# Two GLA output-gate projections move from the key-scoring phase into the value loop, with the key pages spread over ten fillers instead of twelve

A Trainium2 kernel in raw Bass, reviewed for correctness before it was run.

## The reference

~~~python
import math
import jax, jax.numpy as jnp
from jax import lax
import numpy as np
D_MODEL = 1024
BATCH = 1
SEQ = 512
DEPTH = 2
DEC_BATCH = 8
DEC_SEQ = 1
PAST_LEN = 4096
PAGE_SIZE = 128
MLA_HEADS = 8
Q_RANK = 384
KV_RANK = 256
NOPE_DIM = 64
ROPE_DIM = 32
V_DIM = 64
MLA_WIDTH = MLA_HEADS * V_DIM
ROPE_THETA = 10000.0
Q_BLOCK = 128
GMLP_GROUPS = 8
GMLP_CHUNK = 128
GMLP_WIDTH = 512
GMLP_GDIM = GMLP_WIDTH // GMLP_GROUPS
GLA_HEADS = 4
GLA_DK = 64
GLA_DV = 128
GLA_KW = GLA_HEADS * GLA_DK
GLA_VW = GLA_HEADS * GLA_DV
GLA_GATE_RANK = 16
GLA_TAU = 16.0
GLA_CHUNK = 64
N_BRANCH = 3
D_FF = ((8 * D_MODEL // 3 + 255) // 256) * 256
IN_SPLITS = (Q_RANK, KV_RANK, ROPE_DIM, GMLP_WIDTH, GMLP_WIDTH, GLA_KW, GLA_KW, GLA_VW,
             GLA_GATE_RANK, GLA_VW, N_BRANCH * D_MODEL)
D_IN = sum(IN_SPLITS)
kernel_name = 'hybrid_mla_gmlp_gla_decoder_step'
def rmsnorm(x, g, eps=1e-6):
    xf = x.astype(jnp.float32)
    y = xf * lax.rsqrt(jnp.mean(xf * xf, axis=-1, keepdims=True) + eps)
    return (y * g.astype(jnp.float32)).astype(x.dtype)
def layernorm(x, g, b, eps=1e-5):
    xf = x.astype(jnp.float32)
    mu = jnp.mean(xf, axis=-1, keepdims=True)
    xc = xf - mu
    var = jnp.mean(xc * xc, axis=-1, keepdims=True)
    return (xc * lax.rsqrt(var + eps) * g.astype(jnp.float32) + b.astype(jnp.float32)).astype(x.dtype)
def rope(x, pos):
    half = ROPE_DIM // 2
    inv = jnp.power(ROPE_THETA, -jnp.arange(half, dtype=jnp.float32) * 2.0 / ROPE_DIM)
    ang = pos[:, None] * inv[None, :]
    cos = jnp.cos(ang)[None, :, None, :]
    sin = jnp.sin(ang)[None, :, None, :]
    xf = x.astype(jnp.float32)
    x1, x2 = xf[..., :half], xf[..., half:]
    return jnp.concatenate([x1 * cos - x2 * sin, x2 * cos + x1 * sin], axis=-1).astype(x.dtype)
def split_in(z):
    idx = np.cumsum(IN_SPLITS)[:-1].tolist()
    return jnp.split(z, idx, axis=-1)
def mixer_front(x, pos, p):
    b, t = x.shape[:2]
    h = rmsnorm(x, p['g_mix'])
    cq, ckv, kr, u, v, gq, gk, gv, ga, gg, gate = split_in(h @ p['w_in'])
    cq = rmsnorm(cq, p['g_q'])
    q = jnp.einsum('btr,rhd->bthd', cq, p['w_uq'])
    q_nope = q[..., :NOPE_DIM]
    q_rope = rope(q[..., NOPE_DIM:], pos)
    ckv = rmsnorm(ckv, p['g_kv'])
    kr = rope(kr[:, :, None, :], pos)[:, :, 0, :]
    gq = gq.reshape(b, t, GLA_HEADS, GLA_DK) * (GLA_DK ** -0.5)
    gk = gk.reshape(b, t, GLA_HEADS, GLA_DK)
    gv = gv.reshape(b, t, GLA_HEADS, GLA_DV)
    a = ga @ p['w_a2'] + p['b_a']
    logf = (jax.nn.log_sigmoid(a.astype(jnp.float32)) / GLA_TAU).reshape(b, t, GLA_HEADS, GLA_DK)
    return dict(q_nope=q_nope, q_rope=q_rope, ckv=ckv, kr=kr, u=u, v=v,
                gq=gq, gk=gk, gv=gv, logf=logf, gg=gg, gate=gate)
def mla_prompt_attn(q_nope, q_rope, ckv, kr, w_uk, w_uv):
    b, s = q_nope.shape[:2]
    nb = s // Q_BLOCK
    k_nope = jnp.einsum('bsr,rhd->bshd', ckv, w_uk)
    v = jnp.einsum('bsr,rhd->bshd', ckv, w_uv)
    scale = (NOPE_DIM + ROPE_DIM) ** -0.5
    qn = q_nope.reshape(b, nb, Q_BLOCK, MLA_HEADS, NOPE_DIM).swapaxes(0, 1)
    qr = q_rope.reshape(b, nb, Q_BLOCK, MLA_HEADS, ROPE_DIM).swapaxes(0, 1)
    kpos = jnp.arange(s)
    def block(args):
        i, qn_b, qr_b = args
        sc = (jnp.einsum('bqhd,bshd->bhqs', qn_b, k_nope)
              + jnp.einsum('bqhd,bsd->bhqs', qr_b, kr)).astype(jnp.float32) * scale
        qpos = i * Q_BLOCK + jnp.arange(Q_BLOCK)
        mask = kpos[None, :] <= qpos[:, None]
        sc = jnp.where(mask[None, None], sc, -jnp.inf)
        pr = jax.nn.softmax(sc, axis=-1).astype(v.dtype)
        return jnp.einsum('bhqs,bshd->bqhd', pr, v)
    o = lax.map(block, (jnp.arange(nb), qn, qr))
    return o.swapaxes(0, 1).reshape(b, s, MLA_WIDTH)
def mla_sample_attn(q_nope, q_rope, ckv_new, kr_new, ckv_past, kr_past, w_uk, w_uv):
    b, t = q_nope.shape[:2]
    npast = ckv_past.shape[1]
    scale = (NOPE_DIM + ROPE_DIM) ** -0.5
    q_lat = jnp.einsum('bthd,rhd->bthr', q_nope, w_uk)
    s_past = (jnp.einsum('bthr,bsr->bhts', q_lat, ckv_past)
              + jnp.einsum('bthd,bsd->bhts', q_rope, kr_past))
    s_new = (jnp.einsum('bthr,bsr->bhts', q_lat, ckv_new)
             + jnp.einsum('bthd,bsd->bhts', q_rope, kr_new))
    sc = jnp.concatenate([s_past, s_new], axis=-1).astype(jnp.float32) * scale
    causal = jnp.arange(t)[None, :] <= jnp.arange(t)[:, None]
    mask = jnp.concatenate([jnp.ones((t, npast), bool), causal], axis=1)
    sc = jnp.where(mask[None, None], sc, -jnp.inf)
    pr = jax.nn.softmax(sc, axis=-1).astype(ckv_past.dtype)
    o_lat = (jnp.einsum('bhts,bsr->bthr', pr[..., :npast], ckv_past)
             + jnp.einsum('bhts,bsr->bthr', pr[..., npast:], ckv_new))
    o = jnp.einsum('bthr,rhd->bthd', o_lat, w_uv)
    return o.reshape(b, t, MLA_WIDTH)
def gmlp_mix(u, v, p):
    v = layernorm(v, p['g_v'], p['b_v'])
    b, t = v.shape[:2]
    c = min(t, GMLP_CHUNK)
    n = t // c
    vg = v.reshape(b, n, c, GMLP_GROUPS, GMLP_GDIM)
    tri = jnp.tril(jnp.ones((c, c), bool))
    ws = jnp.where(tri[None], p['w_s'][:, :c, :c], 0.0).astype(v.dtype)
    mixed = jnp.einsum('gts,bnsgd->bntgd', ws, vg) + p['b_s'][:, :c].T[None, None, :, :, None]
    return u * mixed.reshape(b, t, GMLP_WIDTH), v
def gla_chunked(q, k, v, logf):
    b, t = q.shape[:2]
    c = GLA_CHUNK
    n = t // c
    def to_chunks(z):
        return z.astype(jnp.float32).reshape(b, n, c, *z.shape[2:]).swapaxes(0, 1)
    tri = jnp.tril(jnp.ones((c, c), bool))[None, :, :, None, None]
    def step(S, inp):
        qi, ki, vi, fi = inp
        bcum = jnp.cumsum(fi, axis=1)
        diff = jnp.where(tri, bcum[:, :, None] - bcum[:, None, :], -jnp.inf)
        A = jnp.sum(qi[:, :, None] * ki[:, None] * jnp.exp(diff), axis=-1)
        o = (jnp.einsum('btsh,bshv->bthv', A, vi)
             + jnp.einsum('bthk,bhkv->bthv', qi * jnp.exp(bcum), S))
        blast = bcum[:, -1]
        S = (jnp.exp(blast)[..., None] * S
             + jnp.einsum('bshk,bshv->bhkv', ki * jnp.exp(blast[:, None] - bcum), vi))
        return S, o
    S0 = jnp.zeros((b, GLA_HEADS, GLA_DK, GLA_DV), jnp.float32)
    S, o = lax.scan(step, S0, (to_chunks(q), to_chunks(k), to_chunks(v), to_chunks(logf)))
    return o.swapaxes(0, 1).reshape(b, t, GLA_HEADS, GLA_DV).astype(v.dtype), S
def gla_recurrent(q, k, v, logf, S0):
    def step(S, inp):
        qt, kt, vt, ft = inp
        S = jnp.exp(ft)[..., None] * S + kt[..., :, None] * vt[..., None, :]
        return S, jnp.einsum('bhk,bhkv->bhv', qt, S)
    xs = tuple(z.astype(jnp.float32).swapaxes(0, 1) for z in (q, k, v, logf))
    S, o = lax.scan(step, S0.astype(jnp.float32), xs)
    return o.swapaxes(0, 1).astype(v.dtype), S
def gla_out(o, gg, g_gla):
    b, t = o.shape[:2]
    return rmsnorm(o, g_gla).reshape(b, t, GLA_VW) * jax.nn.silu(gg)
def merge_and_ffn(x, h_a, h_b, h_c, gate, p):
    b, t = x.shape[:2]
    gates = jax.nn.sigmoid(gate.astype(jnp.float32)).astype(x.dtype).reshape(b, t, N_BRANCH, D_MODEL)
    mix = (gates[:, :, 0] * (h_a @ p['w_pa'])
           + gates[:, :, 1] * (h_b @ p['w_pb'])
           + gates[:, :, 2] * (h_c @ p['w_pc']))
    x = x + mix @ p['w_o']
    gt, up = jnp.split(rmsnorm(x, p['g_ffn']) @ p['w_gu'], 2, axis=-1)
    return x + (jax.nn.silu(gt) * up) @ p['w_down']
def setup_inputs(seed: int = 0) -> dict:
    key = jax.random.key(seed)
    ks = jax.random.split(key, 32)
    f32 = jnp.float32
    n_pages = PAST_LEN // PAGE_SIZE
    n_used = DEC_BATCH * n_pages
    n_pool = (5 * n_used + 3) // 4
    def nrm(k, shape, scale):
        return jax.random.normal(k, shape, f32) * scale
    def gain(k, shape):
        return 1.0 + 0.05 * jax.random.normal(k, shape, f32)
    page_table = jax.random.permutation(ks[5], n_pool)[:n_used].reshape(DEC_BATCH, n_pages).astype(jnp.int32)
    return {
        'x_prompt': nrm(ks[0], (BATCH, SEQ, D_MODEL), 1.0),
        'x_sample': nrm(ks[1], (DEC_BATCH, DEC_SEQ, D_MODEL), 1.0),
        'cache_ckv': nrm(ks[2], (DEPTH, n_pool, PAGE_SIZE, KV_RANK), 1.0),
        'cache_krope': nrm(ks[3], (DEPTH, n_pool, PAGE_SIZE, ROPE_DIM), 1.0),
        'state_gla': nrm(ks[4], (DEPTH, DEC_BATCH, GLA_HEADS, GLA_DK, GLA_DV), 1.0),
        'page_table': page_table,
        'g_mix': gain(ks[6], (DEPTH, D_MODEL)),
        'w_in': nrm(ks[7], (DEPTH, D_MODEL, D_IN), D_MODEL ** -0.5),
        'g_q': gain(ks[8], (DEPTH, Q_RANK)),
        'w_uq': nrm(ks[9], (DEPTH, Q_RANK, MLA_HEADS, NOPE_DIM + ROPE_DIM), Q_RANK ** -0.5),
        'g_kv': gain(ks[10], (DEPTH, KV_RANK)),
        'w_uk': nrm(ks[11], (DEPTH, KV_RANK, MLA_HEADS, NOPE_DIM), KV_RANK ** -0.5),
        'w_uv': nrm(ks[12], (DEPTH, KV_RANK, MLA_HEADS, V_DIM), KV_RANK ** -0.5),
        'g_v': gain(ks[13], (DEPTH, GMLP_WIDTH)),
        'b_v': nrm(ks[14], (DEPTH, GMLP_WIDTH), 0.02),
        'w_s': nrm(ks[15], (DEPTH, GMLP_GROUPS, GMLP_CHUNK, GMLP_CHUNK), GMLP_CHUNK ** -0.5),
        'b_s': 1.0 + nrm(ks[16], (DEPTH, GMLP_GROUPS, GMLP_CHUNK), 0.1),
        'w_a2': nrm(ks[17], (DEPTH, GLA_GATE_RANK, GLA_KW), GLA_GATE_RANK ** -0.5),
        'b_a': nrm(ks[18], (DEPTH, GLA_KW), 0.1),
        'g_gla': gain(ks[19], (DEPTH, GLA_DV)),
        'w_pa': nrm(ks[20], (DEPTH, MLA_WIDTH, D_MODEL), MLA_WIDTH ** -0.5),
        'w_pb': nrm(ks[21], (DEPTH, GMLP_WIDTH, D_MODEL), GMLP_WIDTH ** -0.5),
        'w_pc': nrm(ks[22], (DEPTH, GLA_VW, D_MODEL), GLA_VW ** -0.5),
        'w_o': nrm(ks[23], (DEPTH, D_MODEL, D_MODEL), D_MODEL ** -0.5),
        'g_ffn': gain(ks[24], (DEPTH, D_MODEL)),
        'w_gu': nrm(ks[25], (DEPTH, D_MODEL, 2 * D_FF), D_MODEL ** -0.5),
        'w_down': nrm(ks[26], (DEPTH, D_FF, D_MODEL), D_FF ** -0.5),
        'g_final': gain(ks[27], (D_MODEL,)),
    }
def reference(x_prompt, x_sample, cache_ckv, cache_krope, state_gla, page_table,
              g_mix, w_in, g_q, w_uq, g_kv, w_uk, w_uv, g_v, b_v, w_s, b_s,
              w_a2, b_a, g_gla, w_pa, w_pb, w_pc, w_o, g_ffn, w_gu, w_down, g_final):
    t_p = x_prompt.shape[1]
    t_s = x_sample.shape[1]
    b_s_dec = x_sample.shape[0]
    past = page_table.shape[1] * PAGE_SIZE
    pos_p = jnp.arange(t_p, dtype=jnp.float32)
    pos_s = past + jnp.arange(t_s, dtype=jnp.float32)
    xp, xs = x_prompt, x_sample
    ckv_p, kr_p, gla_p, ckv_s, kr_s, gla_s, gv_s = [], [], [], [], [], [], []
    for l in range(DEPTH):
        p = dict(g_mix=g_mix[l], w_in=w_in[l], g_q=g_q[l], w_uq=w_uq[l], g_kv=g_kv[l],
                 w_uk=w_uk[l], w_uv=w_uv[l], g_v=g_v[l], b_v=b_v[l], w_s=w_s[l], b_s=b_s[l],
                 w_a2=w_a2[l], b_a=b_a[l], g_gla=g_gla[l], w_pa=w_pa[l], w_pb=w_pb[l],
                 w_pc=w_pc[l], w_o=w_o[l], g_ffn=g_ffn[l], w_gu=w_gu[l], w_down=w_down[l])
        f = mixer_front(xp, pos_p, p)
        h_a = mla_prompt_attn(f['q_nope'], f['q_rope'], f['ckv'], f['kr'], p['w_uk'], p['w_uv'])
        h_b, _ = gmlp_mix(f['u'], f['v'], p)
        o_c, s_c = gla_chunked(f['gq'], f['gk'], f['gv'], f['logf'])
        h_c = gla_out(o_c, f['gg'], p['g_gla'])
        xp = merge_and_ffn(xp, h_a, h_b, h_c, f['gate'], p)
        ckv_p.append(f['ckv'])
        kr_p.append(f['kr'])
        gla_p.append(s_c.astype(state_gla.dtype))
        f = mixer_front(xs, pos_s, p)
        ckv_past = cache_ckv[l, page_table].reshape(b_s_dec, past, KV_RANK)
        kr_past = cache_krope[l, page_table].reshape(b_s_dec, past, ROPE_DIM)
        h_a = mla_sample_attn(f['q_nope'], f['q_rope'], f['ckv'], f['kr'], ckv_past, kr_past,
                              p['w_uk'], p['w_uv'])
        h_b, v_new = gmlp_mix(f['u'], f['v'], p)
        o_c, s_c = gla_recurrent(f['gq'], f['gk'], f['gv'], f['logf'], state_gla[l])
        h_c = gla_out(o_c, f['gg'], p['g_gla'])
        xs = merge_and_ffn(xs, h_a, h_b, h_c, f['gate'], p)
        ckv_s.append(f['ckv'])
        kr_s.append(f['kr'])
        gla_s.append(s_c.astype(state_gla.dtype))
        gv_s.append(v_new)
    y_prompt = rmsnorm(xp, g_final)
    y_sample = rmsnorm(xs, g_final)
    return (y_prompt, y_sample, jnp.stack(ckv_p), jnp.stack(kr_p), jnp.stack(gla_p),
            jnp.stack(ckv_s), jnp.stack(kr_s), jnp.stack(gla_s), jnp.stack(gv_s))
_drawn_inputs = setup_inputs
def setup_inputs(seed=0):
    import zlib
    import numpy as np
    out = dict(_drawn_inputs(seed))
    spreads = {}
    factors = {'cache_ckv': 3.006, 'cache_krope': 5.813, 'g_q': 8.0, 'b_v': 2.874, 'g_gla': 2.899}
    for name, (base, spread) in spreads.items():
        noise = np.random.default_rng([zlib.crc32(name.encode()), seed]).standard_normal(out[name].shape)
        drawn = base * np.exp(spread * noise) if base else spread * noise
        out[name] = __import__('jax').numpy.asarray(drawn.astype(out[name].dtype))
    for name, factor in factors.items():
        out[name] = (out[name] * factor).astype(out[name].dtype)
    return out
~~~

## The kernel before

This version passed the check below.

Parts that the change does not touch are left out, as marked.

~~~python
import numpy as np
from contextlib import ExitStack
import concourse.bass as bass
from concourse import mybir
F32, F32R, BF16, I32 = mybir.dt.float32, mybir.dt.float32r, mybir.dt.bfloat16, mybir.dt.int32
ALU, ACT, AX = mybir.AluOpType, mybir.ActivationFunctionType, mybir.AxisListType
D, TP, TS, DEPTH, DEC = 1024, 512, 8, 2, 8
T, HT = TP + TS, (TP + TS) // 2
KD = D // 128
PAGE, NPG = 128, 32
H, QR, KVR, NOPE, ROPE = 8, 384, 256, 64, 32
GW, GH, GV = 512, 4, 128
DFF = 2816
KF = DFF // 128
C_Q, C_KV, C_KR, C_U, C_V = 0, 384, 640, 672, 1184
C_GQ, C_GK, C_GV, C_GA, C_GG, C_GATE = 1696, 1952, 2208, 2720, 2736, 3248
SC = float((NOPE + ROPE) ** -0.5)
NEG = -1e30
LEVELS = [16, 8, 4, 2, 1, 32, 64]
POFF = {3: 0, 0: 512, 2: 640, 1: 1024}
TOFF = {0: 0, 1: 512, 3: 896, 2: 1024}
G_MIX, G_Q, G_KV, G_V, B_V, B_A, G_GLA, G_FFN, G_FIN = 0, 8, 11, 13, 17, 21, 23, 24, 32
RAW_RING, W_RING, AHEAD = 5, 3, 2
K_SLOTS, V_SLOTS = 3, 6
KCOL = 2 * PAGE + PAGE * ROPE // 128
KEY_FILLERS = ("gg00", "gg01", "gq0", "gk0", "gv00", "gv01", "gq1", "gk1", "gv10", "gv11", "gg10", "gg11")
KEYS_FIRST = 2
KEY_STEPS = [(2, 5, 7) if n % 2 == 1 else (3, 7) for n in range(len(KEY_FILLERS))]
KEY_START = [KEYS_FIRST + sum(len(s) for s in KEY_STEPS[:n]) for n in range(len(KEY_FILLERS) + 1)]
KEYS_DONE = {next(n for n in range(len(KEY_FILLERS)) if KEY_START[n + 1] >= 4 * k + 4): k for k in range(8)}
KEY_SLOT = [w % 4 if w < 12 else (w - 12) % K_SLOTS for w in range(32)]
KEY_HOLDER = [max((v for v in range(w) if KEY_SLOT[v] == KEY_SLOT[w]), default=None) for w in range(32)]
FIRST_SLOTS, LATER_SLOTS = (7, 8, 5, 0, 1, 2, 3, 4, 6), (5, 0, 1, 2, 3, 4, 6)
VALUE_SLOT = [FIRST_SLOTS[u % 9] if u < 27 else LATER_SLOTS[(u - 27) % 7] for u in range(64)]
VALUE_HOLDER = [max((v for v in range(u) if VALUE_SLOT[v] == VALUE_SLOT[u]), default=None) for u in range(64)]
SLOT_LEFT = {7: "pe mx3", 8: "pe mx3", 5: "read K29", 0: "read K30", 1: "read K30", 2: "read K31", 3: "read K31", 4: "read K31", 6: "read K31"}
PROMPT_FILLERS = {0: "v3", 1: "u0", 2: "u1", 3: "u2", 6: "u3"}
def constants():
    pos = np.concatenate([np.arange(TP), np.full(TS, NPG * PAGE)]).astype(np.float32)
    inv = np.power(np.float32(10000.0), -np.arange(16, dtype=np.float32) * np.float32(2.0) / np.float32(32.0)).astype(np.float32)
    ang = (pos[None, :] * inv[:, None]).astype(np.float32)
    cos, sin = np.cos(ang), np.sin(ang)
    cos2, sin2 = np.concatenate([cos, cos]), np.concatenate([-sin, sin])
    one = np.ones((64, T), np.float32)
    rot = np.concatenate([one, cos2, sin2, cos2, sin2, one, one[:32], cos2, sin2, one[:32]])
    rot = rot.reshape(3, 128, T).transpose(1, 0, 2).reshape(128, 3 * T)
    i = np.arange(128)
    ident = np.eye(128)
    neg = np.where(i[None, :] <= i[:, None], 0.0, NEG)
    tri = (i[:, None] <= i[None, :]).astype(np.float32)
    row, col = i[:, None] % 32, np.arange(32)[None, :]
    lev = [(row // L + 1 == col // L) & (col // L % 2 == 1) for L in LEVELS[:5]] + [row == col]
# ... lines 53 to 149 left out
class Signals:
# ... lines 151 to 154 left out
    def sem(self, key):
        if key not in self.sems:
            self.sems[key] = self.stack.enter_context(self.nc.semaphore(key))
# ... lines 158 to 181 left out
def plan():
    groups, slabs, narrow = [], [], set()
    def lin(*names):
        for n in names:
            groups.append(n)
# ... lines 187 to 206 left out
    for h in range(8):
# ... lines 208 to 216 left out
        if h % 2 == 0 and h < 6:
            key((h + 2) // 2)
        groups.append(f"pt{h}b")
        if h + 3 < 8:
            lin(f"q{h + 3}")
    groups.extend(["K0", "o7"])
    wide = len(groups)
    for n, name in enumerate(KEY_FILLERS):
        lin(name)
        groups.extend(f"K{w // 4}" for w in range(KEY_START[n], KEY_START[n + 1]) if w % 4 == 0)
        if n == 1:
            groups.extend(["vt01", "vt23"])
        if n == 3:
            groups.extend([f"mx{i}" for i in range(4)])
    groups.extend(["at", "as"])
    lin("g10")
    groups.extend(["pn", "pt0n", "O"])
    for c in range(8):
        if c < 7:
            groups.append(f"pt{c + 1}n")
        if c == 2:
            groups.append("bb")
        lin(f"P1{c}")
        lin(f"g1{c + 1}" if c < 7 else "g00")
    narrow.update(groups[wide:])
    groups.extend(["Vt0", "Vt1", "D0", "D1", "Ot"])
    lin("g01")
    between = (["oh", "Ks0"], ["P00", "Us0"], ["Ks1", "g02", "os0"], ["P01", "Us1"], ["g03", "os1"], ["P02"], ["g04"])
    for n, names in enumerate(between):
        groups.extend([f"L{2 * n}", f"L{2 * n + 1}"])
        for name in names:
            (lin if name[0] in "gP" else groups.append)(name)
    groups.extend(["Kt0", "Kt1"])
    lin("P03")
    groups.extend(["U0", "U1"])
    lin("g05")
    groups.append("oc0")
    lin("P04")
    groups.extend(["no00", "no01", "oc1"])
    lin("g06")
    groups.extend(["no10", "no11"])
    lin("P05", "g07", "P06", "P07", "g20", "g21")
    for m in range(8):
        lin(f"P2{m}")
        if m < 6:
            lin(f"g2{m + 2}")
    lin(*[f"wo{m}" for m in range(8)])
    for f in range(KF):
        lin(f"gt{f}")
        if f == 0:
            groups.append("n2")
# ... lines 268 to 330 left out
def trunk(nc, a, known):
# ... lines 332 to 334 left out
    NS = len(slabs)
    stack = ExitStack()
    with stack:
        S = Signals(nc, stack, known)
# ... lines 339 to 416 left out
        P = [P0, P1]
# ... lines 418 to 514 left out
        PS = stack.enter_context(nc.psum_tensor("PS", [128, 8, 512], F32))
        def bank(g, b=0):
            return PS[:, first_bank[g] + b, :]
        def pair(g, n=HT):
            s = first_bank[g]
            return PS[:, s:s + 2, 0:n]
        def halves(ap):
            return ap.rearrange("p (a b) -> p a b", a=2)
        def rows(w, l, k0, nk, c0, m):
# ... lines 524 to 559 left out
        def _(dve):
# ... lines 561 to 577 left out
            def rsqrt(c, width, eps, out):
                dve.wait_ge(*upto(f"pe {c}"))
                dve.wait_ge(*own())
                dve.tensor_scalar(halves(var[:, :]), pair(c), 1.0 / width, eps, ALU.mult, ALU.add).then_inc(*mark("var_ready", f"free {c}"))
                dve.wait_ge(*upto(f"rs0 {c}"))
                dve.wait_ge(*own())
# ... lines 584 to 608 left out
            def evac(g, dst, src, e=None):
                dve.wait_ge(*upto(f"pe {g}"))
                dve.tensor_copy(dst, src).then_inc(*mark("dve_evac", e or f"free {g}"))
            def scaled_row(x, k, gain, prefix, layer):
                y = ynext()
# ... lines 614 to 640 left out
            for l in range(DEPTH):
                S.enter(l)
                def low_rank(n, dst):
                    weights(si[n])
                    dve.wait_ge(*upto(f"pe {n}"))
                    dve.tensor_tensor(halves(dst), pair(n), halves(rs[:, :]), ALU.mult).then_inc(*mark("dve_evac", f"free {n}"))
                weights(si["ckv0"])
                rsqrt("n1", D, 1e-6, rs)
# ... lines 649 to 652 left out
                dve.wait_ge(*upto("pe kg"))
                dve.tensor_tensor(halves(krt[:, :]), pair("kg"), halves(rotk[:, :]), ALU.mult).then_inc(*mark("value_ready", "y krt"))
                dve.tensor_tensor(halves(ga[0:16, :]), pair("kg")[0:16], halves(rs[0:16, :]), ALU.mult).then_inc(*mark("dve_evac", "free kg"))
                rsqrt("nkv", KVR, 1e-6, var)
                normed(2, lambda k: ckvf[:, k, :], G_KV, ckvh, ckvl, "ckvn", place=lambda k: ckvf[:, k, :])
                low_rank("cq0", cqf[:, 0, :])
                dve.wait_ge(*upto("pe kf"))
                dve.tensor_tensor(halves(krot[:, :]), pair("kf"), halves(rs[:, :]), ALU.mult).then_inc(*mark("value_ready", "krot"))
                S.same("free kf", "krot")
                lo("krot", [(kxl[0][64:128, :], krot[64:128, 0:TP], kxh[0][64:128, :]),
# ... lines 663 to 672 left out
                dve.wait_ge(*own())
                dve.tensor_copy(smp[0:8, 256:288], bank("smpT")[0:8, 256 + 64:256 + 96]).then_inc(*mark("dve_evac", "free smpT"))
                dve.tensor_copy(kn[:, 0:2, :], ckvf[:, :, TP:T])
                dve.tensor_copy(kn[:, 2, :], krot[:, TP:T]).then_inc(*mark("dve_evac", "kn"))
                normed(3, lambda k: cqf[:, k, :], G_Q, cqh, cql, "cqn")
                def queries(h):
# ... lines 679 to 681 left out
                    y = ynext()
                    dve.tensor_tensor(halves(y[:, :]), pair(f"q{h}"), halves(rot[:, e, :]), ALU.mult).then_inc(*mark("value_ready", f"y q{h}"))
                    dve.wait_ge(*upto(f"y q{h}"))
                    dve.wait_ge(*own())
                    dve.tensor_copy(qsf[:, h, :], y[:, TP:T]).then_inc(*mark("dve_evac", f"qs {h}"))
                    lo(f"q{h}", [(qxl[e][:, :], y[:, :], qxh[e][:, :])])
                def keys(j):
# ... lines 689 to 728 left out
                def latent_queries():
# ... lines 730 to 734 left out
                    for e in range(2):
                        for kk in range(6):
                            r, of = (slice(0, 128), e) if kk < 2 else (slice(32 * (kk - 2), 32 * (kk - 2) + 32), 1 - e)
                            src = bank("ql", of)[r, 32 * min(kk, 2):32 * min(kk, 2) + 32].rearrange("p (m b) -> p b m", m=4)
                            for g in range(2):
                                ins = dve.tensor_copy(qlz[r, kk, 4 * g:4 * g + 4, 8 * g + e:8 * g + 8:2], src[:, 4 * g:4 * g + 4, :])
                    ins.then_inc(*mark("dve_evac", "free ql"))
                weights(si["v0"])
                queries(0)
# ... lines 744 to 750 left out
                for h in range(8):
# ... lines 752 to 765 left out
                    elif h == 7:
                        dve.wait_ge(*upto("pe Sn"))
                        dve.tensor_tensor(sn8[:, :], bank("Sn")[:, 0:8], newm[:, 0:8], ALU.add).then_inc(*mark("dve_evac", "free Sn"))
                    if h + 3 < 8:
                        queries(h + 3)
# ... lines 771 to 781 left out
                def key_maximum(n):
                    dve.wait_ge(*upto(f"free K{n}"))
                    dve.tensor_reduce(mxs[:, n:n + 1], scs[:, 512 * n:512 * n + 512], AX.X, ALU.max).then_inc(*mark("dve_evac", f"max K{n}"))
                def spatial():
                    dve.wait_ge(*upto("u scaled"))
                    pend = []
                    for i in range(4):
# ... lines 789 to 793 left out
                        dve.tensor_tensor(y[:, 0:TP].rearrange("p (c t) -> p c t", c=4),
                                          bank(f"mx{i}").rearrange("p (c t) -> p c t", c=4),
                                          bsb[:, i, :].unsqueeze(1).broadcast_to([128, 4, 128]), ALU.add).then_inc(*mark("dve_evac", f"free mx{i}"))
                        dve.wait_ge(*upto(f"free mx{i}"))
                        dve.tensor_tensor(y[:, :], y[:, :], uf[:, i, :], ALU.mult).then_inc(*mark("value_ready", f"y hb{i}"))
# ... lines 799 to 803 left out
                for n, name in enumerate(KEY_FILLERS):
# ... lines 805 to 809 left out
                    if name[:2] == "gq":
                        dve.wait_ge(*upto("ha kept"))
                        dve.wait_ge(*upto(f"pe {name}"))
                        dve.scalar_tensor_tensor(halves(gqs[int(name[2])][:, :]), pair(name), 0.125, halves(rs[:, :]), ALU.mult, ALU.mult).then_inc(*mark("dve_evac", f"free {name}"))
                    else:
                        p, e = int(name[2]), int(name[-1])
# ... lines 816 to 818 left out
                        dve.wait_ge(*upto(f"pe {name}"))
                        dve.tensor_tensor(halves(dst), pair(name), halves(rs[:, :]), ALU.mult).then_inc(*mark("dve_evac", f"free {name}"))
                    if n == 2:
                        dve.wait_ge(*upto("act uf"))
# ... lines 823 to 836 left out
                def gate(j, m):
                    dve.wait_ge(*upto(f"pe g{j}{m}"))
                    dve.wait_ge(*own())
                    if (j, m) == (1, 0):
                        dve.wait_ge(*upto("lo hb3"))
                    dve.tensor_tensor(halves(gsig[m % 2][:, :]), pair(f"g{j}{m}"), halves(rs[:, :]), ALU.mult).then_inc(*mark("gate_scaled", f"gate {j}{m}"))
                def merged(j, m):
                    dve.wait_ge(*upto(f"sig {j}{m}"))
                    dve.wait_ge(*upto(f"pe P{j}{m}"))
                    if j == 1:
                        dve.tensor_tensor(halves(macc[:, m, :]), pair(f"P1{m}"), halves(gsig[m % 2][:, :]), ALU.mult).then_inc(*mark("dve_evac", f"free P1{m}"))
                        return
                    dve.wait_ge(*own())
                    dve.tensor_tensor(halves(gtmp[:, :]), pair(f"P{j}{m}"), halves(gsig[m % 2][:, :]), ALU.mult).then_inc(*mark("dve_evac", f"free P{j}{m}"))
                    dve.wait_ge(*upto(f"free P{j}{m}"))
                    if j == 0:
# ... lines 853 to 857 left out
                def difference(i):
# ... lines 859 to 861 left out
                    if i < 14:
                        L = LEVELS[i // 2]
# ... lines 864 to 868 left out
                    else:
                        bv = bts[p][:, :].rearrange("p (c t) -> p c t", c=4)
                        dve.tensor_tensor(dds[i % 3][:, :].rearrange("p (c t) -> p c t", c=4),
                                          bv[:, :, 127:128].broadcast_to([128, 4, 128]), bv, ALU.subtract).then_inc(*mark("value_ready", f"D {i}"))
                def decayed(i):
                    p, z, d = i % 2, zzs[i % 4], dds[i % 3]
                    dve.wait_ge(*upto(f"E {i}"))
                    if i >= 4:
                        dve.wait_ge(*upto(f"pe L{i - 4}"))
                    if i < 14:
                        def at(tile, odd):
                            return tile[:, 0:TP].rearrange("p (n two t) -> p n two t", two=2, t=LEVELS[i // 2])[:, :, odd, :]
                        dve.tensor_tensor(at(z, 0), at(gks[p], 0), at(d, 0), ALU.mult)
                        ins = dve.tensor_tensor(at(z, 1), at(gqs[p], 1), at(d, 1), ALU.mult)
                    else:
                        ins = dve.tensor_tensor(z[:, :], (gks if i < 16 else gqs)[p][:, 0:TP], d[:, :], ALU.mult)
                    ins.then_inc(*mark("value_ready", f"z {i}"))
                evac("pn", pTn[:, :], bank("pn")[0:8, 0:128])
                evac("pt0n", pT[0][:, :, :].rearrange("p a b -> p (a b)"), bank("pt0n"))
                weights(si["g10"])
                gate(1, 0)
                for c in range(8):
                    if c:
                        gate(1, c)
                    if c < 7:
                        if c:
                            dve.wait_ge(*upto(f"read V{8 * c - 1}"))
                        evac(f"pt{c + 1}n", pT[(c + 1) % 2][:, :, :].rearrange("p a b -> p (a b)"), bank(f"pt{c + 1}n"))
                    if c == 1:
                        dve.wait_ge(*upto("softplus"))
                        dve.tensor_tensor(ztok[:, :, :], ztok[:, :, :], stok[:, :, :], ALU.subtract)
                        dve.tensor_tensor(zsm[:, 0, :], zsm[:, 0, :], zsm[:, 1, :], ALU.subtract).then_inc(*mark("value_ready", "lf"))
                    weights(si[f"P1{c}"])
                    if c == 5:
                        for p in range(2):
                            dve.wait_ge(*upto(f"free gq{p}"))
                            dve.wait_ge(*upto(f"free gk{p}"))
                        dve.wait_ge(*upto("free bb"))
                        dve.wait_ge(*upto("pe pt2n"))
                        for i in range(3):
                            difference(i)
                    if c == 6:
                        dve.wait_ge(*upto("pe pt6n"))
                        for i in range(2):
                            decayed(i)
                            difference(i + 3)
                    if c == 7:
                        for i in (2, 3):
                            decayed(i)
                            difference(i + 3)
                    merged(1, c)
                    weights(si[f"g1{c + 1}" if c < 7 else "g00"])
                gate(0, 0)
                dve.wait_ge(*upto("exps 7"))
                dve.tensor_reduce(rec[:, 0:1], lc[:, :], AX.X, ALU.add).then_inc(*mark("dve_step"))
                dve.wait_ge(*own())
                dve.reciprocal(rec[:, 1:2], rec[:, 0:1]).then_inc(*mark("dve_step"))
                dve.wait_ge(*own())
                dve.tensor_scalar(rec[:, 2:4], newm[:, 8:10], rec[:, 1:2], None, ALU.mult).then_inc(*mark("dve_step"))
                dve.wait_ge(*own())
                dve.wait_ge(*upto("pe O"))
                dve.tensor_scalar(Oacc[:, :], bank("O")[:, 0:256], rec[:, 2:3], None, ALU.mult).then_inc(*mark("dve_step"))
                dve.wait_ge(*own())
                dve.scalar_tensor_tensor(Oacc[:, :], bank("O")[:, 256:512], rec[:, 3:4], Oacc[:, :], ALU.mult, ALU.add).then_inc(*mark("dve_evac", "free O"))
                def spread_queries():
                    dve.wait_ge(*upto("pe O"))
                    dve.memset(gqb[:, :, :, :], 0.0).then_inc(*mark("dve_step"))
                    dve.wait_ge(*own())
                    for p in range(2):
                        for e in range(2):
                            r = slice(64 * e, 64 * e + 64)
                            ins = dve.tensor_copy(gqb[r, p, :, e], gqs[p][r, TP:T])
                    ins.then_inc(*mark("value_ready", "gqb"))
                def sample_output():
                    dve.wait_ge(*upto("pe oh"))
                    src = bank("oh")[:, 0:64].rearrange("p (m e b) -> p e m b", e=2, b=8)
                    for e in range(2):
                        r = slice(64 * e, 64 * e + 64)
                        ins = dve.tensor_copy(ysm[r, :, :], src[r, e, :, :])
                    ins.then_inc(*mark("dve_evac", "free oh"))
                    lo("ysm", [(brl[0][:, :, TP:T], ysm[:, :, :], brh[0][:, :, TP:T])])
                def sample_state(p):
# ... lines 951 to 955 left out
                    dve.tensor_tensor(S1[:, :, :].rearrange("p (a q) v -> p a (q v)", a=2), pair(f"Us{p}", 512),
                                      S0[:, :, :].rearrange("p (a q) v -> p a (q v)", a=2), ALU.add).then_inc(*mark("dve_evac", f"free Us{p}"))
                def near(i):
                    p, n = i % 2, i // 2
                    dve.wait_ge(*upto(f"pe L{i}"))
                    dve.wait_ge(*upto(f"free L{i - 2}" if n else f"free D{p}"))
                    dve.copy_predicated(ATd[p][:, :, :, :], lev[:, n, :].bitcast(I32).unsqueeze(1).unsqueeze(1).broadcast_to([128, 2, 4, 32]),
                                        pair(f"L{i}", 128).rearrange("p a (c t) -> p a c t", c=4)).then_inc(*mark("dve_evac", f"free L{i}"))
                def gated(m):
                    weights(si[f"P0{m}"])
                    merged(0, m)
                dve.wait_ge(*upto("pe pt7n"))
                for p in range(2):
                    dve.wait_ge(*upto(f"pe D{p}"))
                    dve.tensor_tensor(ATd[p][:, :, :, :], pair(f"D{p}", 128).rearrange("p a (c t) -> p a c t", c=4),
                                      lev[:, 5, :].unsqueeze(1).unsqueeze(1).broadcast_to([128, 2, 4, 32]), ALU.mult).then_inc(*mark("dve_evac", f"free D{p}"))
                evac("Ot", OT[:, :, :].rearrange("p a b -> p (a b)"), bank("Ot")[:, 0:256])
                weights(si["g01"])
# ... lines 974 to 1008 left out
                for p in range(2):
# ... lines 1010 to 1013 left out
                    for c in range(4):
# ... lines 1015 to 1017 left out
                        if c < 3:
                            ins.then_inc(*mark("dve_step"))
                    ins.then_inc(*mark("dve_evac", f"free U{p}"))
                def head_variances(p):
                    for e in range(2):
                        dve.wait_ge(*upto(f"pe no{p}{e}"))
                        dve.tensor_scalar(halves(hv[e][:, :]), pair(f"no{p}{e}"), 1.0 / GV, 1e-6, ALU.mult, ALU.add).then_inc(*mark("var_ready", f"free no{p}{e}"))
                def head_roots(p):
                    for e in range(2):
# ... lines 1027 to 1034 left out
                def head_output(p, e):
# ... lines 1036 to 1041 left out
                    dve.wait_ge(*own())
                    dve.tensor_tensor(y[:, :], y[:, :], sgs[p][:, e, :], ALU.mult).then_inc(*mark("value_ready", f"y hc{p}{e}"))
                    return y
                def head_low(p, e, y):
# ... lines 1046 to 1086 left out
                def gather(c, m):
                    if 2 <= m < 8:
                        dve.wait_ge(*upto(f"square {c}{m - 1}"))
                        dve.wait_ge(*own())
                        dve.tensor_tensor(rs[:, :], rs[:, :], sq[(m - 1) % 2][:, :], ALU.add).then_inc(*mark("squares_added", f"added {c}{m - 1}"))
                prev = None
                for m in range(8):
                    weights(si[f"wo{m}"])
                    gather("n2", m)
                    dve.wait_ge(*upto(f"pe wo{m}"))
                    dve.tensor_tensor(halves(xT[:, m, :]), pair(f"wo{m}"), halves(xT[:, m, :]), ALU.add).then_inc(*mark("dve_evac", f"free wo{m}"))
                    y = scaled_row(xT, m, G_FFN, "f", l)
                    if prev is not None:
# ... lines 1100 to 1103 left out
                for f in range(KF):
# ... lines 1105 to 1110 left out
                    dve.wait_ge(*own())
                    dve.tensor_tensor(halves(fsig[f % 2][:, :]), pair(f"gt{f}"), halves(rs[:, :]), ALU.mult).then_inc(*mark("gate_scaled", f"scaled {f}"))
                    if prev is not None:
                        lo(f"ff{f - 1}", [(fl[:, f - 1, :], prev[:, :], fh[:, f - 1, :])])
                    weights(si[f"up{f}"])
                    dve.wait_ge(*upto(f"silu {f}"))
                    dve.tensor_tensor(fsig[f % 2][:, :], fsig[f % 2][:, :], rs[:, :], ALU.mult).then_inc(*mark("dve_step"))
                    dve.wait_ge(*own())
                    dve.wait_ge(*upto(f"pe up{f}"))
                    dve.tensor_tensor(halves(y[:, :]), pair(f"up{f}"), halves(fsig[f % 2][:, :]), ALU.mult).then_inc(*mark("value_ready", f"y ff{f}"))
                    prev = y
                lo(f"ff{KF - 1}", [(fl[:, KF - 1, :], prev[:, :], fh[:, KF - 1, :])])
                prev = None
                for m in range(8):
# ... lines 1125 to 1127 left out
                    dve.wait_ge(*upto(f"pe dn{m}"))
                    dve.tensor_tensor(halves(xT[:, m, :]), pair(f"dn{m}"), halves(xT[:, m, :]), ALU.add).then_inc(*mark("dve_evac", f"free dn{m}"))
                    if l + 1 < DEPTH:
                        if m == 0:
# ... lines 1132 to 1139 left out
            dve.wait_ge(*own())
            dve.tensor_scalar(halves(var[:, :]), PS[:, 6:8, 0:HT], 1.0 / D, 1e-6, ALU.mult, ALU.add).then_inc(*mark("end_var"))
            dve.wait_ge(S.sem("end_rs0"), 1)
            dve.tensor_tensor(rs[:, :], rs0[:, :], rs0[:, :], ALU.mult).then_inc(S.sem("end_step"), 1)
            dve.wait_ge(S.sem("end_step"), 1)
            dve.scalar_tensor_tensor(rs[:, :], rs[:, :], -0.5, var[:, :], ALU.mult, ALU.mult).then_inc(S.sem("end_step"), 1)
            dve.wait_ge(S.sem("end_step"), 2)
            dve.scalar_tensor_tensor(rs[:, :], rs[:, :], 1.5, rs0[:, :], ALU.add, ALU.mult).then_inc(S.sem("end_step"), 1)
            dve.wait_ge(S.sem("end_step"), 3)
            for k in range(8):
# ... lines 1150 to 1152 left out
        def _(act):
# ... lines 1154 to 1171 left out
            def square(src, halved=False):
                i = nsq[0]
                if i >= 2:
                    act.wait_ge(*upto(f"sq used {i - 2}"))
                act.activation(halves(sq[i % 2][:, :]) if halved else sq[i % 2][:, :], src, ACT.Square).then_inc(*mark("square_ready", f"sq {i}"))
                nsq[0] += 1
            def hi(name, pieces, after):
# ... lines 1179 to 1206 left out
            for l in range(DEPTH):
# ... lines 1208 to 1261 left out
                def branch_b(name):
                    weights(si[name])
                    act.wait_ge(*upto(f"pe {name}"))
                    dst = (vf if name[0] == "v" else uf)[:, int(name[1]), :]
                    act.activation(halves(dst), pair(name), ACT.Copy).then_inc(*mark("act_evac", f"free {name}"))
                act.wait_ge(*upto("x kept"))
                act.wait_ge(*upto("lo h7", l - 1))
# ... lines 1269 to 1302 left out
                def gate(j, m):
                    weights(si[f"g{j}{m}"])
                    act.wait_ge(*upto(f"gate {j}{m}"))
                    act.activation(gsig[m % 2][:, :], gsig[m % 2][:, :], ACT.Sigmoid).then_inc(*mark("act_step", f"sig {j}{m}"))
                def branch_c(name):
                    if name[:2] == "gg":
                        act.wait_ge(*upto(f"free {name}"))
# ... lines 1310 to 1330 left out
                act.wait_ge(*upto("zmin s"))
                act.activation(zsm[:, 1, :], bank("as")[:, 0:16], ACT.Abs).then_inc(*mark("act_evac", "free as"))
                for tile, scale, func, bias in ((stok, -1.0, ACT.Exp, 0.0), (stok, 1.0, ACT.Ln, one1[:, :])):
                    act.wait_ge(*own())
                    act.activation(tile[:, :, :], tile[:, :, :], func, bias=bias, scale=scale)
                    act.activation(zsm[:, 1, :], zsm[:, 1, :], func, bias=bias, scale=scale).then_inc(*mark("act_step", "softplus" if func == ACT.Ln else None))
                gate(1, 0)
                def decays(i):
                    p = i % 2
                    if i < 16:
                        act.wait_ge(*upto(f"D {i}"))
                        act.activation(dds[i % 3][:, :], dds[i % 3][:, :], ACT.Exp).then_inc(*mark("act_evac", f"E {i}"))
                    else:
                        act.wait_ge(*upto(f"z {i - 3}"))
                        act.activation(dds[i % 3][:, :], bts[p][:, :], ACT.Exp).then_inc(*mark("act_evac", f"E {i}"))
                for c in range(8):
                    weights(si[f"P1{c}"])
                    if c == 2:
                        act.wait_ge(*upto("pe bb"))
                        for p in range(2):
                            ins = act.activation(bts[p][:, :], bank("bb", p), ACT.Copy, scale=1.0 / 16.0)
                        ins.then_inc(*mark("act_evac", "free bb"))
                    if c < 7:
                        gate(1, c + 1)
                    if c == 5:
                        for i in range(3):
                            decays(i)
                    if c == 6:
                        for i in (3, 4):
                            decays(i)
                    if c == 7:
                        act.activation(efs[:, :, :], zsm[:, 0, :].rearrange("p (a b) -> p a b", a=2), ACT.Exp, scale=1.0 / 16.0)
                        for p in range(2):
                            act.activation(ebl[:, p, :], bts[p][:, 127:TP:128], ACT.Exp).then_inc(*mark("act_step", "ebl" if p else None))
                        for i in (5, 6):
                            decays(i)
                def far(i):
                    p = i % 2
                    act.wait_ge(*upto("AT empty"))
                    act.wait_ge(*upto(f"pe L{i}"))
                    src = pair(f"L{i}", 512).rearrange("p a (c t) -> p a c t", c=4)
                    if i < 12:
                        for h in (0, 64):
                            ins = act.activation(ATs[p][h:h + 32, :, :, h + 32:h + 64], src[h:h + 32, :, :, h + 32:h + 64], ACT.Copy)
                    else:
                        ins = act.activation(ATs[p][0:64, :, :, 64:128], src[0:64, :, :, 64:128], ACT.Copy)
                    ins.then_inc(*mark("act_evac", f"free L{i}"))
                def collected(p):
                    act.wait_ge(*upto(f"free L{8 + p}"))
# ... lines 1380 to 1486 left out
                def row_square(c, m):
                    if m == 1 or m == 2:
                        act.wait_ge(*upto("pe no11" if c == "n2" else "pe n2"))
                    elif m:
                        act.wait_ge(*upto(f"added {c}{m - 2}"))
                    act.activation(sq[m % 2][:, :] if m else rs[:, :], xT[:, m, :], ACT.Square).then_inc(*mark("square_ready", f"square {c}{m}"))
                for m in range(9):
                    if m < 8:
# ... lines 1495 to 1527 left out
        def _(pe):
# ... lines 1529 to 1539 left out
            def passes(out, w, x, k, first, last):
                pe.matmul(out, w[0], x[0], start=first, stop=False)
                pe.matmul(out, w[1], x[0], start=False, stop=False)
                return pe.matmul(out, w[0], x[1], start=False, stop=last)
            def linear(g, parts, xh, xl, c0=0, full=T, ready=None, within={}):
                begin(g)
                total = sum(nk_of(n) for n in parts)
# ... lines 1547 to 1596 left out
            for l in range(DEPTH):
# ... lines 1598 to 1844 left out
                for k in range(8):
# ... lines 1846 to 1850 left out
                    for b in range(2):
                        c = slice(HT * b, HT * b + HT)
                        ins = passes(bank("g10", b)[:, 0:HT], [slab("g10", True)[:, k, :], slab("g10", False)[:, k, :]],
                                     [hh[:, k, c], hl[:, k, c]], k, k == 0, k == 7)
                ins.then_inc(*mark("group_ready", "pe g10"))
                begin("O")
                pe.wait_ge(*upto("free pn"))
                for bj in range(4):
                    r = slice(32 * bj, 32 * bj + 32)
                    pe.matmul(bank("O")[r, :].rearrange("p (g r) -> p g r", g=2), pTn[:, r],
                              smp[:, 0:256].unsqueeze(1).broadcast_to([8, 2, 256]), start=True, stop=False)
                for c in range(8):
                    if c < 7:
                        turn_scores(c + 1)
                    values(4 * c)
                    values(4 * c + 1)
                    if c == 2:
                        begin("bb")
                        pe.wait_ge(*upto("lf"))
                        for p in range(2):
                            for n in range(4):
                                ins = pe.matmul(bank("bb", p)[:, 128 * n:128 * n + 128], ztok[:, n, 128 * p:128 * p + 128], tri[:, :], start=True, stop=True)
                        ins.then_inc(*mark("group_ready", "pe bb"))
                    pe.wait_ge(*upto("lo hb3"))
                    linear(f"P1{c}", [f"P1{c}"], brh[1], brl[1])
                    values(4 * c + 2)
                    if c < 7:
                        values(4 * c + 3)
                        linear(f"g1{c + 1}", [f"g1{c + 1}"], hh, hl)
                    else:
                        linear("g00", ["g00"], hh, hl)
                        values(4 * c + 3)
                def gate(j, m, within={}):
                    linear(f"g{j}{m}", [f"g{j}{m}"], hh, hl, within=within)
                def branch(j, m):
                    pe.wait_ge(*upto("lo ysm" if j == 0 else "lo hc11"))
                    linear(f"P{j}{m}", [f"P{j}{m}"], brh[j], brl[j])
                def sample_output():
                    begin("oh")
                    pe.wait_ge(*upto("free Ot"))
                    pe.wait_ge(*upto("ld wuvf"))
                    for m in range(4):
                        for k in range(2):
                            x = OT[:, k, :].rearrange("p (j x g h) -> p x h g j", j=4, x=2, g=2)[:, 0, 2 * m:2 * m + 2, :, :]
                            ins = pe.matmul(bank("oh")[:, 16 * m:16 * m + 16].rearrange("p (e g j) -> p e g j", e=2, g=2),
                                            wuvf[:, k, 128 * m:128 * m + 128], x, start=k == 0, stop=k == 1)
                    ins.then_inc(*mark("group_ready", "pe oh"))
                def level(i):
                    p, z = i % 2, zzs[i % 4]
                    L = LEVELS[i // 2]
                    begin(f"L{i}")
                    pe.wait_ge(*upto(f"z {i}"))
                    for c in range(4):
                        for h in range(0, 128, max(32, 2 * L)):
# ... lines 1905 to 2140 left out
        def _(pool):
            S.enter(-1)
            pool.wait_ge(*upto("pages clamped"))
            for l in range(DEPTH):
# ... lines 2145 to 2148 left out
                for k in range(4):
                    pool.wait_ge(*upto(f"free v{k}"))
                    pool.tensor_tensor(vf[:, k, :], vf[:, k, :], rs[:, :], ALU.mult).then_inc(*mark("pool_step"))
                    if k == 0:
                        continue
# ... lines 2154 to 2186 left out
_INS = ["x_prompt", "x_sample", "cache_ckv", "cache_krope", "state_gla", "page_table", "g_mix", "w_in", "g_q", "w_uq",
        "g_kv", "w_uk", "w_uv", "g_v", "b_v", "w_s", "b_s", "w_a2", "b_a", "g_gla", "w_pa", "w_pb", "w_pc", "w_o",
        "g_ffn", "w_gu", "w_down", "g_final"]
_OUTS = [("y_t", (128, KD, T)), ("new_ckv_prompt", (DEPTH, 128, 2, TP)), ("new_krope_prompt", (DEPTH, ROPE, TP)),
# ... lines 2191 to 2193 left out
def kernel(**inputs):
# ... lines 2195 to 2204 left out
    for _ in range(2):
        nc = _bacc.Bacc("TRN2", target_bir_lowering=False, num_devices=1, dynamic_dma_scratch_size=8192)
        a = {n: nc.dram_tensor(f"in_{n}", v.shape, _mybir.dt.from_np(v.dtype), kind="ExternalInput").ap()
             for n, v in arrays.items()}
        for n, shape in _OUTS:
            a[n] = nc.dram_tensor(f"out_{n}", shape, _mybir.dt.float32, kind="ExternalOutput").ap()
        a["ha_keep"] = nc.dram_tensor("ha_keep", (128, 4, TP), _mybir.dt.float32, kind="Internal").ap()
        a["x_keep"] = nc.dram_tensor("x_keep", (128, KD, T), _mybir.dt.float32, kind="Internal").ap()
# ... lines 2213 to 2222 left out
~~~

## The change

The decode attention hides its page traffic behind dense projections. This version takes `gg10` and `gg11` out of `KEY_FILLERS` and runs them after `g13` and `g16` in the value loop, so that the value phase has more matmul work to cover its page loads. The ten remaining key fillers each carry three key pages, which keeps the total at 32. Plan, vector, scalar and tensor programs all receive the two groups at the same point in the weight-slab order.

~~~diff
--- before.py
+++ after.py
@@ -22,11 +22,12 @@
 G_MIX, G_Q, G_KV, G_V, B_V, B_A, G_GLA, G_FFN, G_FIN = 0, 8, 11, 13, 17, 21, 23, 24, 32
 RAW_RING, W_RING, AHEAD = 5, 3, 2
 K_SLOTS, V_SLOTS = 3, 6
 KCOL = 2 * PAGE + PAGE * ROPE // 128
-KEY_FILLERS = ("gg00", "gg01", "gq0", "gk0", "gv00", "gv01", "gq1", "gk1", "gv10", "gv11", "gg10", "gg11")
+KEY_FILLERS = ("gg00", "gg01", "gq0", "gk0", "gv00", "gv01", "gq1", "gk1", "gv10", "gv11")
 KEYS_FIRST = 2
-KEY_STEPS = [(2, 5, 7) if n % 2 == 1 else (3, 7) for n in range(len(KEY_FILLERS))]
+KEY_STEPS = [(2, 5, 7)] * len(KEY_FILLERS)
+VALUE_FILLERS = {2: "gg10", 5: "gg11"}
 KEY_START = [KEYS_FIRST + sum(len(s) for s in KEY_STEPS[:n]) for n in range(len(KEY_FILLERS) + 1)]
 KEYS_DONE = {next(n for n in range(len(KEY_FILLERS)) if KEY_START[n + 1] >= 4 * k + 4): k for k in range(8)}
 KEY_SLOT = [w % 4 if w < 12 else (w - 12) % K_SLOTS for w in range(32)]
 KEY_HOLDER = [max((v for v in range(w) if KEY_SLOT[v] == KEY_SLOT[w]), default=None) for w in range(32)]
@@ -237,8 +238,10 @@
         if c == 2:
             groups.append("bb")
         lin(f"P1{c}")
         lin(f"g1{c + 1}" if c < 7 else "g00")
+        if c in VALUE_FILLERS:
+            lin(VALUE_FILLERS[c])
     narrow.update(groups[wide:])
     groups.extend(["Vt0", "Vt1", "D0", "D1", "Ot"])
     lin("g01")
     between = (["oh", "Ks0"], ["P00", "Us0"], ["Ks1", "g02", "os0"], ["P01", "Us1"], ["g03", "os1"], ["P02"], ["g04"])
@@ -889,8 +892,12 @@
                 gate(1, 0)
                 for c in range(8):
                     if c:
                         gate(1, c)
+                    if c - 1 in VALUE_FILLERS:
+                        name = VALUE_FILLERS[c - 1]
+                        dve.wait_ge(*upto(f"pe {name}"))
+                        dve.tensor_tensor(halves(sgs[int(name[2])][:, int(name[3]), :]), pair(name), halves(rs[:, :]), ALU.mult).then_inc(*mark("dve_evac", f"free {name}"))
                     if c < 7:
                         if c:
                             dve.wait_ge(*upto(f"read V{8 * c - 1}"))
                         evac(f"pt{c + 1}n", pT[(c + 1) % 2][:, :, :].rearrange("p a b -> p (a b)"), bank(f"pt{c + 1}n"))
@@ -917,8 +924,10 @@
                             decayed(i)
                             difference(i + 3)
                     merged(1, c)
                     weights(si[f"g1{c + 1}" if c < 7 else "g00"])
+                    if c in VALUE_FILLERS:
+                        weights(si[VALUE_FILLERS[c]])
                 gate(0, 0)
                 dve.wait_ge(*upto("exps 7"))
                 dve.tensor_reduce(rec[:, 0:1], lc[:, :], AX.X, ALU.add).then_inc(*mark("dve_step"))
                 dve.wait_ge(*own())
@@ -1351,8 +1360,11 @@
                             ins = act.activation(bts[p][:, :], bank("bb", p), ACT.Copy, scale=1.0 / 16.0)
                         ins.then_inc(*mark("act_evac", "free bb"))
                     if c < 7:
                         gate(1, c + 1)
+                    if c in VALUE_FILLERS:
+                        weights(si[VALUE_FILLERS[c]])
+                        branch_c(VALUE_FILLERS[c])
                     if c == 5:
                         for i in range(3):
                             decays(i)
                     if c == 6:
@@ -1876,8 +1888,10 @@
                     values(4 * c + 2)
                     if c < 7:
                         values(4 * c + 3)
                         linear(f"g1{c + 1}", [f"g1{c + 1}"], hh, hl)
+                        if c in VALUE_FILLERS:
+                            linear(VALUE_FILLERS[c], [VALUE_FILLERS[c]], hh, hl)
                     else:
                         linear("g00", ["g00"], hh, hl)
                         values(4 * c + 3)
                 def gate(j, m, within={}):
~~~

## The check

The check is the build for the chip, then a run in the instruction-level simulator with its race detector on. The run must end, and the outputs must be finite and agree with the reference within bounds. The ways it can end:

A. it passes
B. a data race: two accesses to the same memory (SBUF, PSUM or DRAM) that nothing orders, a PSUM bank conflict among them
C. a semaphore race: a wait that different increments can meet, or an increment or clear that is not ordered with a wait and can change what the wait sees
D. deadlock or hang: instructions wait on each other for ever, whether the build finds the cycle, the simulator stops, or the run times out
E. NaN or inf turns up in an output or on the way
F. wrong values: finite, but they differ from the reference by more than the check allows
G. a read of memory that was never written or still holds another tile's data, or an access out of bounds
H. the build refuses the kernel: no space, an operand or instruction that the hardware rules do not allow, or a check of the builder such as low-precision accumulation
I. the chip stops the program with an error

## The review, before the run

**Key counts.** The old steps give 6·2 + 6·3 = 30 pages. The new ones give 10·3 = 30, and with `KEYS_FIRST = 2` both reach 32. `KEY_START` becomes 2, 5, 8, 11, 14, 17, 20, 23, 26, 29, 32. `KEYS_DONE` maps n = 0, 1, 3, 4, 5, 7, 8, 9 to K0 to K7. No n repeats, so no `key_maximum` is lost. Each page is read no later, relative to a given filler, than before. `KEY_SLOT`, `KEY_HOLDER` and the `SLOT_LEFT` labels are unchanged. Safe.

**Weight slabs.** The plan order at c = 2 is P12, g13, gg10, P13, g14. DVE calls `weights` for P12, g13, gg10. ACT calls P12, then g13 inside `gate(1, 3)`, then gg10. PE runs P12, g13, gg10. All four agree, and the same holds at c = 5. Taking `weights(s)` to prepare slab s+2 in a ring of three, it needs PE done with slab s-1. `weights(gg10)` then needs g13 finished, and g13 and gg10 were already split. No cycle.

**DVE, ACT and PE order in the value loop.** PE begins g13, gg10, pt4n, P13. DVE frees them in the same order: `gate(1, 3)`, the new multiply, `evac("pt4n")`, `merged(1, 3)`. ACT passes `gate 13`, signals `sig 13`, then waits `free gg10`. DVE signals that before it needs `sig 13`. At c = 5, ACT waits `free gg11` before `decays(0..2)`. DVE produces it at c = 6 before `decayed(0)` waits `E 0`, and D 0 to D 2 were issued at c = 5. No circular wait.

**PSUM banks.** The new groups are appended before `narrow.update(groups[wide:])`, so they share the restricted allocation that protects the long-lived `O`. The Trainium skill's PSUM page makes overlapping engine accesses to one bank and quadrant an error. DVE waits `pe gg10` before reading, and the next owner is gated through `begin` on `free gg10`.

**Destination.** `name[2]` and `name[3]` give sgs[1][:, 0] and sgs[1][:, 1]. `halves` matches the pair's two 260-column parts. The visible later reader is `head_output`, well after c = 6. The tile was previously live from n = 10, so the later write shortens its lifetime. ACT touches it only after `free gg10`. In layer 1, DVE's own layer 0 reads lie far behind.

**Numerics.** `hh`, `hl` and `rs` are still valid, because `gate(1, …)` and `gate(0, …)` use the same three in this phase. The product is the same, with no extra rounding.

**Least trust: the key groups in the narrow bank plan.** New order: gk0, K3, mx0–mx3, gv00, K4. K3 opens at page 12 inside gk0 and closes at page 15 inside gv00, so it now stays open across four mx banks plus the gv00 pair. If the plan gave mx or gv00 K3's bank, PE would wait for a group that it has not finished.

The passing version has a close parallel. K1 opened in gg01, stayed open across vt01, vt23 and the start of gq0, and closed at page 7. K2 opened in the same linear at page 8. If each vt is a pair, that is also 1 + 4 + 2 banks. The old schedule also closed one K and opened the next inside gq, gk, gv and gg fillers, so that handshake had been exercised. The allocation code is not shown, and a different ring phase could still matter.

A second, smaller doubt is K1, now evacuated at n = 1 rather than n = 2, and K3 to K7 one or two fillers earlier. An unwaited overlay of `scs` could be exposed as a race.

The visible waits close every other suspicion.

Chances: A 0.68, B 0.08, C 0.02, D 0.13, E 0.01, F 0.03, G 0.02, H 0.02, I 0.01.

Forecast: A

## The result

The version deadlocked.

~~~text
DeadlockException: Deadlock detected!
simulate(): machine quiescent with 7 timeline(s) still parked — deadlock:
  core 0 I-34344: parked on SemWait { wait: SyncWait { sync_type: semaphore, id: 134, ant_name: Some("values_read"), wait_mode: sem_ge_imm, wait_value: Some(34), wait_reg: None }, receive_overhead_ns: 0 }
  core 0 I-34852: parked on SemWait { wait: SyncWait { sync_type: semaphore, id: 134, ant_name: Some("values_read"), wait_mode: sem_ge_imm, wait_value: Some(33), wait_reg: None }, receive_overhead_ns: 8 }
  core 0 I-4104: parked on SemWait { wait: SyncWait { sync_type: semaphore, id: 132, ant_name: Some("gate_scaled"), wait_mode: sem_ge_imm, wait_value: Some(4), wait_reg: None }, receive_overhead_ns: 8 }
  core 0 I-4106: parked on DeviceAcquire { device: Engine { engine: Activation, component: WAIT_STAGE }, role: OTHER, parts: DeviceParts { mask: 65535, mode: 0 } }
  core 0 I-871: parked on SemWait { wait: SyncWait { sync_type: semaphore, id: 108, ant_name: Some("w_high_ready"), wait_mode: sem_ge_imm, wait_value: Some(47), wait_reg: None }, receive_overhead_ns: 7 }
  core 0 I-873: parked on DeviceAcquire { device: Engine { engine: DVE, component: WAIT_STAGE }, role: OTHER, parts: DeviceParts { mask: 65535, mode: 0 } }
  core 0 I-9669: parked on SemWait { wait: SyncWait { sync_type: semaphore, id: 132, ant_name: Some("gate_scaled"), wait_mode: sem_ge_imm, wait_value: Some(4), wait_reg: None }, receive_overhead_ns: 12 }
  Core 0: DVE waits for ACT, ACT waits for DVE.
  Core 0: DVE is stuck at I-871 (TensorTensor, kernel.py:573): w_high_ready (Sem108) is 46 and must be >= 47. ACT I-4107 (Activation, kernel.py:1177) would add 1, but comes 2 instructions after I-4104, where ACT is stuck; 279 more instructions would add to it.
  Core 0: ACT is stuck at I-4104 (Activation, kernel.py:1315): gate_scaled (Sem132) is 3 and must be >= 4. DVE I-874 (TensorTensor, kernel.py:845) would add 1, but comes 2 instructions after I-871, where DVE is stuck; 88 more instructions would add to it.
  Core 0: PL is stuck at I-34852 (FusedRegOps, just before kernel.py:2192): values_read (Sem134) is 32 and must be >= 33. PE I-9729 (Matmult, kernel.py:1798) would add 1, but comes 58 instructions after I-9669, where PE is stuck; 93 more instructions would add to it.
  Core 0: SP is stuck at I-34344 (FusedRegOps, just before kernel.py:2128): values_read (Sem134) is 32 and must be >= 34. PE I-9729 (Matmult, kernel.py:1798) would add 1, but comes 58 instructions after I-9669, where PE is stuck; 93 more instructions would add to it.
[cut]
~~~

## The repair

A later version passed the same check. Against the failing version:

~~~diff
--- before.py
+++ after.py
@@ -1353,22 +1353,23 @@
                         act.wait_ge(*upto(f"z {i - 3}"))
                         act.activation(dds[i % 3][:, :], bts[p][:, :], ACT.Exp).then_inc(*mark("act_evac", f"E {i}"))
                 for c in range(8):
                     weights(si[f"P1{c}"])
                     if c == 2:
                         act.wait_ge(*upto("pe bb"))
                         for p in range(2):
                             ins = act.activation(bts[p][:, :], bank("bb", p), ACT.Copy, scale=1.0 / 16.0)
                         ins.then_inc(*mark("act_evac", "free bb"))
+                    if c in VALUE_FILLERS:
+                        weights(si[VALUE_FILLERS[c]])
                     if c < 7:
                         gate(1, c + 1)
                     if c in VALUE_FILLERS:
-                        weights(si[VALUE_FILLERS[c]])
                         branch_c(VALUE_FILLERS[c])
                     if c == 5:
                         for i in range(3):
                             decays(i)
                     if c == 6:
                         for i in (3, 4):
                             decays(i)
                     if c == 7:
                         act.activation(efs[:, :, :], zsm[:, 0, :].rearrange("p (a b) -> p a b", a=2), ACT.Exp, scale=1.0 / 16.0)
~~~

## Which parts matter

Each of these was run through the same check:

- only the part of the repair at lines 1362 to 1362 (from `if c < 7:`) of the failing version: passed the check
- only the part of the repair at lines 1365 to 1365 (from `weights(si[VALUE_FILLERS[c]])`) of the failing version: deadlocked, as before

## Why

**The fault.** ACT calls `weights` for the extra gate slab after a wait that DVE can satisfy only once DVE has its own call for that slab behind it. At c = 2, `VALUE_FILLERS[c]` is `gg10`.

ACT, in code order:

1. `weights(si[f"P1{c}"])`, then the `bb` copies.
2. `gate(1, c + 1)`: `weights(si["g13"])`, then `act.wait_ge(*upto(f"gate {j}{m}"))` for `gate 13`, then the Sigmoid.
3. The added `weights(si[VALUE_FILLERS[c]])`, then `branch_c`.

DVE, in code order:

1. Trip c = 2 ends with `merged(1, c)`, `weights(si["g13"])` and the added `weights(si[VALUE_FILLERS[c]])`.
2. Trip c = 3 begins with `gate(1, c)`, whose multiply marks `gate_scaled` as `gate 13`.

So DVE's preparation for `gg10` stands before the mark, and ACT's stands after the wait for it.

**The message.** The visible `gate_scaled` marks run `gate 10`, `gate 11`, `gate 12`, `gate 13`. The FFN's `scaled` marks come later. A value of 3 with 4 wanted is therefore `gate 13` of the first layer.

- ACT is parked at kernel.py:1315. Nine lines had been added above it, so this is the Sigmoid in ACT's `gate`.
- The DVE instruction that would supply the count is at line 845, three added lines above it. This is the multiply in DVE's `gate`.
- DVE is parked two instructions earlier, at line 573, wanting `w_high_ready` 47 and seeing 46.
- ACT's I-4107 would add that count, but it follows the parked Sigmoid.

Each engine holds the other's increment behind its own wait. PE also wants `gate_scaled` 4. PL and SP want `values_read`, which PE would raise. These three wait downstream of the cycle and are not part of it.

**Why the old version ran.** Before ACT's wait for `gate 1{c+1}`, both engines had called `weights` for the same slabs, the last being `g1{c+1}`. The change added one more call, before the mark on DVE and after the wait on ACT.

**The repair.** It inserts `if c in VALUE_FILLERS: weights(si[VALUE_FILLERS[c]])` ahead of `gate(1, c + 1)` on ACT. ACT now raises `w_high_ready` before it waits, so DVE can finish the slab and reach `gate(1, 3)`. The insertion alone passed the check. It changes the real order of producer and waiter, so it is a cure.

Deleting the later `weights` call, by itself, still deadlocked. ACT's next visible `weights` call is then `P13` in the following trip, still behind the wait. With the insertion in place the later call does no harm, so the deletion is tidying.

The same shape exists at c = 5 with `gg11` and `gate(1, 6)`. The run stopped before it, and the insertion covers it through the same condition. The repair touches neither the key schedule, the plan, PE nor the new DVE multiply.

**Not settled.** The bodies of both `weights` functions are left out. After the repair ACT calls `weights` for `gg10` before `g13`, against the plan order. With the insertion alone it calls it twice for `gg10`. Both versions passed, which suggests that the function advances up to an index and skips finished slabs, but no printed line shows it. Whether count 47 belongs to `gg10`'s own slab or to one prepared ahead is open too, and the cycle is the same either way. Moving DVE's call after its `gate(1, c + 1)` instead was not run.

## On a chip

The same two waits would hang a chip, because ACT and DVE each take their instructions in order and neither increment can come first. This rests on the code order and on the Trainium skill's page "Debugging Trainium Hangs", which lists an unsatisfiable set of semaphore waits as a cause of hangs; no chip run is shown.

## The review in hindsight

The step that went wrong is in the weight-slab paragraph: "DVE calls `weights` for P12, g13, gg10. ACT calls P12, then g13 inside `gate(1, 3)`, then gg10. PE runs P12, g13, gg10. All four agree". It compared the sequence of `weights` calls on each engine and left out the other waits and marks that lie between them. The sentence itself says that g13's call is inside `gate(1, 3)`, and ACT's `gate` waits for `gate 13` directly after that call.

The next paragraph then began DVE's order at `gate(1, 3)` and went on: "ACT passes `gate 13`, signals `sig 13`, then waits `free gg10`". It assumed that DVE reaches `gate(1, 3)`, although the added DVE call sits at the end of trip c = 2, before it.

The placement on both engines was printed. That DVE's preparation waits for ACT's high part is in left-out lines. The pairs `slab("g10", True)` and `slab("g10", False)`, and `lo` calls that take the high tile as an operand, were a visible hint that one engine makes the high part and the other the low.

The least trust went to the key groups' banks, which had no part in the failure. D received 0.13, for that other reason.

## What to carry to other kernels

When two engines prepare the two halves of one operand in step, write each engine's calls in one list together with every other wait and mark between them. Equal call order is not enough: where a preparation waits for its partner's half and stands before a mark on one engine, the partner must not make that half only after its wait for that mark. When a call is added beside a helper, open the helper, because a wait inside it can split what looks like one place in the loop.
